# Adaptive-norm layer with two gated feed-forwards and a convolution-attention mixer

A Trainium2 kernel in Tile, and a series of changes to it. Each change is traced through the code, then its result is given.

The activations live transposed in SBUF as eight `x` tiles of 128 by 512, and two gated feed-forwards with a convolution and attention mixer between them add into these tiles before a final norm. `Weights` streams each weight unit through four `raw`, `whi` and `wlo` slots and splits it into a high and a low float32r part, and `mm3` multiplies with three matmuls. PSUM holds eight tags, `b0` to `b7`, of one slot and one 2 KiB bank each, which accumulators, norm rows and small reductions share in turn. The `Flow` queue decides only where in the traced code the delayed pieces stand. The framework tracks the accesses of each tile, adds all semaphores, and gives a slot to the next tile of a tag once the readers of the earlier one are done.

## The inputs

The reference program's inputs, by name, type and shape:

~~~text
x: float32 [1, 512, 1024]
c: float32 [1, 1024]
positions: int32 [1, 512]
w_ada: float32 [1, 1024, 9216]
b_ada: float32 [1, 9216]
g_ffn1: float32 [1, 1024]
w1_gate: float32 [1, 1024, 2816]
w1_up: float32 [1, 1024, 2816]
w1_down: float32 [1, 2816, 1024]
g_mix: float32 [1, 1024]
w_in: float32 [1, 1024, 2840]
conv_w: float32 [1, 3, 512]
cmp_pos_k: float32 [1, 32, 64]
cmp_pos_v: float32 [1, 32, 64]
w_cmpk1: float32 [1, 2048, 256]
w_cmpk2: float32 [1, 256, 64]
w_cmpv1: float32 [1, 2048, 256]
w_cmpv2: float32 [1, 256, 64]
g_out_conv: float32 [1, 512]
g_out_attn: float32 [1, 512]
w_out: float32 [1, 1024, 1024]
g_ffn2: float32 [1, 1024]
w2_gate: float32 [1, 1024, 2816]
w2_up: float32 [1, 1024, 2816]
w2_down: float32 [1, 2816, 1024]
g_final: float32 [1024]
~~~

## The kernel

This version passes the check below.

~~~python
import heapq
import math
from contextlib import ExitStack
import numpy as np
import concourse.bass as bass
import concourse.tile as tile
from concourse import mybir
from concourse._compat import with_exitstack
F32 = mybir.dt.float32
F32R = mybir.dt.float32r
BF16 = mybir.dt.bfloat16
I32 = mybir.dt.int32
AF = mybir.ActivationFunctionType
OP = mybir.AluOpType
AX = mybir.AxisListType
PSUM = bass.MemoryType.PSUM
P = 128
T = 512
D = 1024
DK = D // P
F = 2816
FK = F // P
FH = FK // 2
NB = T // P
HD = 64
NPAIR = 4
SCALE = HD ** -0.5
EPS = 1e-6
NEG = -1e30
NC_CMP = 31
UNIT = 1024
GRP = 3
TAU0, TAU = 9.0, 9.8
MAGIC = 1.5 * 2.0 ** 23
PI2_1 = 6.28125
PI2_2 = round((2 * math.pi - PI2_1) * 2 ** 21) / 2 ** 21
PI2_3 = 2 * math.pi - PI2_1 - PI2_2
_COLS = {}
_at = 0
for _n, _w in (("c", 8), ("g1", 8), ("b", 72), ("gm", 8), ("g2", 8), ("gf", 8), ("gc", 4), ("ga", 4),
               ("cw", 12), ("pk", 32), ("pv", 32), ("w2k", 128), ("w2v", 128)):
    _COLS[_n] = (_at, _w)
    _at += _w
N_COLS = _at
SOON = 88
_CON = {}
_at = 0
for _n, _w in (("ident", 128), ("one", 1), ("sel", 4), ("rot", 128), ("mask", 128), ("valid", 128), ("blk", 2),
               ("freq", 1), ("sgn", 1), ("isrot", 1), ("eps", 1), ("halfpi", 1)):
    _CON[_n] = (_at, _w)
    _at += _w
N_CON = _at
class Flow:
    def __init__(self):
        self.now, self.n, self.q, self.inside = 0.0, 0, [], False
    def at(self, delay, f, *args):
        self.n += 1
        heapq.heappush(self.q, (self.now + delay, self.n, f, args))
    def chain(self, *steps):
        (delay, f), rest = steps[0], steps[1:]
        def go():
            f()
            if rest:
                self.chain(*rest)
        self.at(delay, go)
    def tick(self, cost):
        self.now += cost
        if not self.inside:
            self.run(self.now)
    def run(self, until):
        self.inside = True
        while self.q and self.q[0][0] <= until:
            t, _, f, args = heapq.heappop(self.q)
            self.now = max(self.now, t)
            f(*args)
            until = max(until, self.now) if until < 1e9 else until
        self.inside = False
    def finish(self):
        self.run(1e12)
@with_exitstack
def tile_hymba_layer(ctx: ExitStack, tc: tile.TileContext, xT, pos, cols_d, con_d, wa0, wa1, f1a, f1b, f1d,
                     wia, wib, wiv, wc1, woa, wob, f2a, f2b, f2d, out):
    nc = tc.nc
    const = ctx.enter_context(tc.tile_pool(name="const", bufs=1))
    wp = ctx.enter_context(tc.tile_pool(name="wp", bufs=4))
    hp = ctx.enter_context(tc.tile_pool(name="hp", bufs=1))
    sp = ctx.enter_context(tc.tile_pool(name="sp", bufs=2))
    ps = ctx.enter_context(tc.tile_pool(name="ps", bufs=1, space=PSUM))
    flow = Flow()
    FULL = slice(0, T)
    HALVES = (slice(0, T // 2), slice(T // 2, T))
    def bank(i, shape=(P, T)):
        return ps.tile(list(shape), F32, name=f"b{i}")
    def mm(o, lhsT, rhs, start, stop):
        n = rhs.free_size()
        nc.tensor.matmul(o, lhsT, rhs, start=start, stop=stop)
        flow.tick(max(n / 2400, 0.085) if lhsT.dtype != F32 else max(n / 600, 0.2))
    def mm3(o, w, x_, start, stop):
        n = x_[0].free_size()
        nc.tensor.matmul(o, w[0], x_[0], start=start, stop=False)
        nc.tensor.matmul(o, w[0], x_[1], start=False, stop=False)
        nc.tensor.matmul(o, w[1], x_[0], start=False, stop=stop)
        flow.tick(3 * max(n / 2400, 0.09))
    def transpose(o, i, ident):
        nc.tensor.transpose(o, i, ident)
        flow.tick(0.109)
    class Weights:
        def __init__(self, units):
            self.units, self.raw, self.tiles = units, {}, {}
            self.loaded = self.made = self.used = self.freed = 0
            self.ahead = 3
        def load(self):
            src, n = self.units[self.loaded][0], self.units[self.loaded][0].shape[-1]
            w = wp.tile([P, UNIT], F32, name="raw")
            nc.sync.dma_start(w[:, :n], src)
            self.raw[self.loaded] = w
            self.loaded += 1
        def make(self):
            src, eng = self.units[self.made]
            n = src.shape[-1]
            w = self.raw.pop(self.made)
            hi = wp.tile([P, UNIT], F32R, name="whi")
            lo = wp.tile([P, UNIT], F32R, name="wlo")
            nc.scalar.activation(hi[:, :n], w[:, :n], AF.Copy)
            eng.tensor_sub(lo[:, :n], w[:, :n], hi[:, :n].bitcast(F32))
            self.tiles[self.made] = (hi, lo)
            self.made += 1
        def pump(self):
            while self.made < min(self.freed + 4, self.used + self.ahead, len(self.units)):
                if self.loaded <= self.made:
                    self.load()
                self.make()
            while self.loaded < min(self.made + 4, len(self.units)):
                self.load()
        def next(self, keep=False):
            if not keep:
                self.freed = self.used
            i = self.used
            self.used += 1
            self.pump()
            return self.tiles[i]
        def free(self, n):
            self.freed += n
            self.pump()
    DV, PO = nc.vector, nc.gpsimd
    def ffn_units(wa, wb, wd, first):
        u = [(wa[d], first) for d in range(DK)]
        u += [(wb[f - GRP, i], DV) for f in range(GRP, FH) for i in range(2)]
        u += [(wd[0, n], DV) for n in range(FH)]
        u += [(wb[f - GRP, i], DV) for f in range(FH, FK) for i in range(2)]
        return u + [(wd[1, n], DV) for n in range(FH)]
    FILL = ["cv", "q2", "ck"] + [f"c{n}" for n in range(5)] + ["q3"] + [f"c{n}" for n in range(5, 12)]
    mix_units = [(wia[d], PO if d > 3 else DV) for d in range(DK)] + [(wiv[u], PO) for u in range(3)]
    for f in FILL:
        if f in ("cv", "ck"):
            mix_units += [(wc1[int(f == "cv"), u], PO) for u in range(4)]
        else:
            mix_units += [(wib[int(f[1:]) - 2 if f[0] == "q" else 2 + int(f[1:])], PO)]
    mix_units += [(woa[k], PO) for k in range(DK)] + [(wob[d], DV) for d in range(3)]
    W = Weights(ffn_units(f1a, f1b, f1d, PO) + mix_units + ffn_units(f2a, f2b, f2d, DV))
    col = const.tile([P, N_COLS], F32, name="col")
    con = const.tile([P, N_CON], F32, name="con")
    nc.sync.dma_start(col[:, :SOON], cols_d[:, :SOON])
    x = [const.tile([P, T], F32, name=f"x{d}") for d in range(DK)]
    def cv(n, i=0, w=1):
        a = _COLS[n][0] + i
        return col[:, a:a + w]
    def kv(n, i=0, w=None):
        a, full = _CON[n]
        return con[:, a + i:a + i + (full if w is None else w)]
    def split(src, hi, lo):
        nc.scalar.activation(hi, src, AF.Copy)
        nc.vector.tensor_sub(lo, src, hi.bitcast(F32))
    def rsqrt(v, y, u):
        n = 3
        guess = float(0x5f3759df - (n << 23) - (1 << 31))
        nc.vector.tensor_scalar(y.bitcast(I32), v.bitcast(I32), -0.5, guess, op0=OP.mult, op1=OP.add)
        for i in range(n):
            s = -0.125 * (-2.0) ** i
            nc.vector.scalar_tensor_tensor(u, y, 1.0 / (s * s), y, op0=OP.mult, op1=OP.mult)
            nc.vector.tensor_mul(u, u, v)
            nc.vector.scalar_tensor_tensor(y, u, 3.0, y, op0=OP.subtract, op1=OP.mult)
    cact = const.tile([P, DK], F32, name="cact")
    nc.scalar.activation(cact, cv("c", 0, 8), AF.Silu)
    mod = const.tile([P, 9, DK], F32, name="mod")
    am = const.tile([P, 3, DK], F32, name="am")
    gb = const.tile([P, DK], F32, name="gb")
    nc.vector.scalar_tensor_tensor(gb, cv("b", 8, 8), 1.0, cv("g1", 0, 8), op0=OP.add, op1=OP.mult)
    g8 = {0: "g1", 1: "gm", 2: "g2"}
    class Norm:
        def __init__(self, banks):
            self.s = sp.tile([P, T], F32, name="ssum", bufs=1)
            self.banks, self.rb, self.first = banks, {}, set()
        def add(self, d, ts):
            q = sp.tile([P, T], F32, name="sq")
            new = ts.start not in self.first
            self.first.add(ts.start)
            if ts == FULL:
                self.first |= {h.start for h in HALVES}
            o = self.s if new else q
            nc.scalar.activation(o[:, ts], x[d][:, ts], AF.Square)
            if not new:
                nc.vector.tensor_add(self.s[:, ts], self.s[:, ts], q[:, ts])
        def stats(self, i, ts):
            nb = (ts.stop - ts.start) // P
            at = 0
            if i < len(self.banks):
                self.b = bank(self.banks[i])
            else:
                at = ts.start
            self.at = at
            v = sp.tile([P, 3, NB], F32, name="rstd")
            for t in range(nb):
                mm(self.b[:, at + t:at + t + 1], self.s[:, ts.start + t * P:ts.start + (t + 1) * P], kv("one"), True, True)
            nc.vector.tensor_scalar(v[:, 0, :nb], self.b[:, at:at + nb], 1.0 / D, EPS, op0=OP.mult, op1=OP.add)
            rsqrt(v[:, 0, :nb], v[:, 1, :nb], v[:, 2, :nb])
            self.r = v
        def rows(self, i, ts):
            nb = (ts.stop - ts.start) // P
            for t in range(nb):
                transpose(self.b[:, self.at + t * P:self.at + (t + 1) * P], self.r[:, 1, t:t + 1].to_broadcast([P, P]), kv("ident"))
            self.rb[i] = self.b[:, self.at:self.at + nb * P]
    hhi, hlo = {}, {}
    def build_h(s, d, ts, rb, between=lambda: None):
        if ts.start == 0:
            hhi[d] = hp.tile([P, T], F32R, name=f"hhi{d}")
            hlo[d] = hp.tile([P, T], F32R, name=f"hlo{d}")
        t = sp.tile([P, T], F32, name="tmp", bufs=3)[:, :ts.stop - ts.start]
        nc.vector.scalar_tensor_tensor(t, x[d][:, ts], am[:, s, d:d + 1], rb, op0=OP.mult, op1=OP.mult)
        sh = mod[:, 3 * s, d:d + 1]
        nc.scalar.activation(hhi[d][:, ts], t, AF.Identity, bias=sh)
        between()
        nc.vector.scalar_tensor_tensor(hlo[d][:, ts], t, sh, hhi[d][:, ts].bitcast(F32), op0=OP.add, op1=OP.subtract)
    def cols(w, j, n=P):
        return w[0][:, j * n:(j + 1) * n], w[1][:, j * n:(j + 1) * n]
    def h_of(d, ts=FULL):
        return hhi[d][:, ts], hlo[d][:, ts]
    def residual(d, a, gate, ts=FULL):
        nc.vector.scalar_tensor_tensor(x[d][:, ts], a[:, ts], gate, x[d][:, ts], op0=OP.mult, op1=OP.add)
    def in_halves(parts, norm):
        for i, ts in enumerate(HALVES):
            for d, f in parts:
                f(ts)
                norm.add(d, ts)
            flow.chain((1.7, lambda i=i, ts=ts: norm.stats(i, ts)), (3.2, lambda i=i, ts=ts: norm.rows(i, ts)))
    def first_group(s, norm):
        order = [(0, 0), (0, 1), (0, 2), (0, 3), (1, 0), (1, 1), (0, 4), (1, 2), (0, 5), (1, 3), (0, 6), (1, 4),
                 (0, 7), (1, 5), (1, 6), (1, 7)]
        accs, ws, built = {}, {}, 0
        for n, (i, d) in enumerate(order):
            while i not in norm.rb:
                assert flow.q
                flow.run(flow.q[0][0])
            while built < min(len(order), n + 3) and order[built][0] in norm.rb:
                j, e = order[built]
                build_h(s, e, HALVES[j], norm.rb[j])
                built += 1
            if i == 0:
                ws[d] = W.next(keep=d > 0)
            ts = HALVES[i]
            for j in range(6):
                if n == 0:
                    accs[j] = bank(j)
                mm3(accs[j][:, ts], cols(ws[d], j), h_of(d, ts), n == 0, n == len(order) - 1)
            if i == 1:
                W.free(1)
        return accs
    def project(a):
        w = W.next()
        for d in range(DK):
            mm3(a, cols(w, d), h_of(d), d == 0, d == DK - 1)
        return a
    def ffn(s, gp, accs, aside=lambda f: None):
        ghi, glo = {}, {}
        turn = [0]
        def acc():
            turn[0] += 1
            return bank((turn[0] - 1) % 6)
        def glu(f, pg, pu):
            sg = gp.tile([P, T], F32, name="sg", bufs=2)
            nc.scalar.activation(sg, pg, AF.Silu)
            g = sp.tile([P, T], F32, name="tmp", bufs=3)
            nc.vector.tensor_mul(g, sg, pu)
            ghi[f] = gp.tile([P, T], F32R, name="ghi", bufs=FH)
            glo[f] = gp.tile([P, T], F32R, name="glo", bufs=FH)
            split(g, ghi[f], glo[f])
        gate = [mod[:, 3 * s + 2, d:d + 1] for d in range(DK)]
        tiles = {}
        def part(half, d, a, ts, keep=False):
            for k in range(FH):
                u, j = divmod(d * FH + k, 8)
                if (half, u) not in tiles:
                    tiles[half, u] = W.next(keep)
                f = half * FH + k
                mm3(a[:, ts], cols(tiles[half, u], j), (ghi[f][:, ts], glo[f][:, ts]), k == 0, k == FH - 1)
            residual(d, a, gate[d], ts)
        for f in range(GRP):
            glu(f, accs[2 * f], accs[2 * f + 1])
        for f in range(GRP, FK):
            if f == FH:
                for d in range(DK):
                    part(0, d, acc(), FULL)
            pg = project(bank(6) if f == GRP else acc())
            pu = project(bank(7) if f == GRP else acc())
            glu(f, pg, pu)
            aside(f)
        norm = Norm((6, 7))
        for d in range(DK - 2):
            part(1, d, bank((d + 4) % 6), FULL)
            norm.add(d, FULL)
        a = {d: bank((d + 4) % 6) for d in (DK - 2, DK - 1)}
        in_halves([(d, lambda ts, d=d: part(1, d, a[d], ts, True)) for d in a], norm)
        return norm
    start = ctx.enter_context(ExitStack())
    ap = start.enter_context(tc.tile_pool(name="ap", bufs=2))
    wf = {}
    def load_first(d):
        wf[d] = ap.tile([P, DK, 2 * P], F32, name="wfirst", bufs=DK)
        nc.sync.dma_start(wf[d], wa0[d])
    norm = Norm((6,))
    load_first(0)
    for i, ts in enumerate(HALVES):
        for d in range(DK):
            nc.sync.dma_start(x[d][:, ts], xT[d][:, ts])
        if i == 0:
            nc.sync.dma_start(con[:, :P + 5], con_d[:, :P + 5])
    for d in range(DK):
        if d < 4:
            W.load()
        if d:
            load_first(d)
    nc.sync.dma_start(col[:, SOON:], cols_d[:, SOON:])
    nc.sync.dma_start(con[:, P + 5:], con_d[:, P + 5:])
    a_of = {}
    def ada_first(d):
        w = wf.pop(d)
        a_of[d] = a = ap.tile([P, 3, 2 * P], F32, name="afirst")
        for k in range(2):
            nc.scalar.activation(a[:, 1 + k], w[:, 6 + k], AF.Copy, scale=cact[:, 6 + k:7 + k])
        nc.gpsimd.tensor_add(a[:, 1], a[:, 1], a[:, 2])
        for k in range(6):
            o, sc = a[:, 0], cact[:, k:k + 1]
            if k < 1:
                nc.vector.tensor_scalar(o, w[:, k], sc, None, op0=OP.mult)
            else:
                nc.vector.scalar_tensor_tensor(o, w[:, k], sc, o, op0=OP.mult, op1=OP.add)
        nc.gpsimd.tensor_add(a[:, 0], a[:, 0], a[:, 1])
    def modulation(d):
        pc = bank(7, (P, 2))
        for i in range(2):
            mm(pc[:, i:i + 1], a_of[d][:, 0, i * P:(i + 1) * P], kv("one"), True, True)
        nc.scalar.activation(am[:, 0, d:d + 1], pc[:, 1:2], AF.Identity, scale=cv("g1", d), bias=gb[:, d:d + 1])
        nc.scalar.activation(mod[:, 0, d:d + 1], pc[:, 0:1], AF.Identity, bias=cv("b", d))
    ada_first(0)
    for i, ts in enumerate(HALVES):
        for d in range(DK):
            norm.add(d, ts)
        norm.stats(i, ts)
        norm.rows(i, ts)
        if i == 0:
            modulation(0)
    W.ahead = 1
    W.pump()
    accs = {j: bank(j) for j in range(6)}
    for d in range(DK):
        if d + 1 < DK:
            ada_first(d + 1)
        w = W.next()
        for i, ts in enumerate(HALVES):
            build_h(0, d, ts, norm.rb[i])
            for j in range(6):
                mm3(accs[j][:, ts], cols(w, j), h_of(d, ts), d == 0 and i == 0, d == DK - 1 and i == 1)
        if d + 1 < DK:
            modulation(d + 1)
    W.ahead = 3
    start.close()
    order = [2, 4, 3, 5, 7, 6, 8]
    ada_acc = [None]
    aq_exit = ExitStack()
    aq = aq_exit.enter_context(tc.tile_pool(name="aq", bufs=2))
    aw = {}
    AHEAD = 4
    def ada_load(n):
        if n < 7 * DK:
            aw[n] = aq.tile([P, D], F32, name="araw", bufs=AHEAD)
            nc.sync.dma_start(aw[n], wa1[n // DK, n % DK])
    def ada_step(n):
        i, k = divmod(n, DK)
        w = aw.pop(n)
        if k == 0:
            ada_acc[0] = aq.tile([P, D], F32, name="adaacc")
            nc.vector.tensor_scalar(ada_acc[0], w, cact[:, 0:1], None, op0=OP.mult)
        else:
            a = ada_acc[0]
            nc.vector.scalar_tensor_tensor(a, w, cact[:, k:k + 1], a, op0=OP.mult, op1=OP.add)
        ada_load(n + AHEAD)
        if k < DK - 1:
            return
        a, m, pc = ada_acc[0], order[i], bank(7, (P, DK))
        def reduce(d):
            mm(pc[:, d:d + 1], a[:, d * P:(d + 1) * P], kv("one"), True, True)
            if d < DK - 1:
                return
            nc.vector.tensor_add(mod[:, m], pc, cv("b", m * 8, 8))
            s, r = divmod(m, 3)
            if r == 1:
                nc.vector.scalar_tensor_tensor(am[:, s], mod[:, m], 1.0, cv(g8[s], 0, 8), op0=OP.add, op1=OP.mult)
            elif r == 2 and s != 1:
                nc.vector.tensor_scalar(mod[:, m], mod[:, m], 0.5, None, op0=OP.mult)
        for d in range(DK):
            flow.at(14.0 + 1.5 * d, reduce, d)
    ctab = const.tile([P, T], F32, name="ctab")
    stab = const.tile([P, T], F32, name="stab")
    def rope_tables():
        pi = aq.tile([P, T], I32, name="posi", bufs=1)
        nc.sync.dma_start(pi, bass.AP(tensor=pos.tensor, offset=pos.offset, ap=[[0, P], [1, T]]))
        yield
        ang, k, kh = ctab, stab, aq.tile([P, T], F32, name="kh", bufs=1)
        nc.vector.tensor_copy(kh, pi)
        nc.vector.tensor_scalar(ang, kh, kv("freq"), None, op0=OP.mult)
        yield
        nc.vector.tensor_scalar(k, ang, 1.0 / (2 * math.pi), MAGIC, op0=OP.mult, op1=OP.add)
        nc.vector.tensor_scalar(k, k, MAGIC, None, op0=OP.subtract)
        yield
        nc.vector.tensor_scalar(kh, k, MAGIC * 4096, None, op0=OP.add)
        nc.vector.tensor_scalar(kh, kh, MAGIC * 4096, None, op0=OP.subtract)
        yield
        nc.vector.tensor_sub(k, k, kh)
        for c in (PI2_1, PI2_2, PI2_3):
            nc.vector.scalar_tensor_tensor(ang, kh, -c, ang, op0=OP.mult, op1=OP.add)
            nc.vector.scalar_tensor_tensor(ang, k, -c, ang, op0=OP.mult, op1=OP.add)
            yield
        nc.vector.tensor_scalar(ang, ang, 3.1415925, -3.1415925, op0=OP.min, op1=OP.max)
        nc.scalar.activation(stab, ang, AF.Sin)
        nc.vector.scalar_tensor_tensor(ang, ang, -1.0, ang, op0=OP.mult, op1=OP.max)
        yield
        nc.vector.tensor_scalar(stab, stab, kv("sgn"), None, op0=OP.mult)
        nc.scalar.activation(ctab, ang, AF.Sin, scale=-1.0, bias=kv("halfpi"))
        yield
        nc.vector.tensor_scalar(ctab, ctab, 1.0, kv("isrot"), op0=OP.subtract, op1=OP.mult)
        nc.vector.tensor_scalar(ctab, ctab, 1.0, None, op0=OP.add)
    tables = rope_tables()
    def aside1(f):
        for n in range((f - GRP) * 3, min((f - GRP) * 3 + 3, 7 * DK)):
            ada_step(n)
        if f >= FH - 3:
            next(tables, None)
    for n in range(AHEAD):
        ada_load(n)
    with tc.tile_pool(name="g0", bufs=1) as gp:
        norm = ffn(0, gp, accs, aside1)
    aq_exit.close()
    with ExitStack() as mixer:
        mx = mixer.enter_context(tc.tile_pool(name="mx", bufs=1))
        pa = mixer.enter_context(tc.tile_pool(name="pa", bufs=1))
        early = ExitStack()
        me = early.enter_context(tc.tile_pool(name="me", bufs=1))
        LO_, HI_ = slice(0, HD), slice(HD, P)
        ident = kv("ident")
        accs = first_group(1, norm)
        identb = mx.tile([P, P], BF16, name="identb")
        maskb = mx.tile([P, P], BF16, name="maskb")
        nc.gpsimd.tensor_copy(identb, ident)
        nc.gpsimd.tensor_copy(maskb, kv("mask"))
        Vh = mx.tile([P, NB, 2, 3 * HD], F32R, name="Vh")
        Vl = mx.tile([P, NB, 2, 3 * HD], F32R, name="Vl")
        for v in (Vh, Vl):
            nc.gpsimd.memset(v[:, :, :, HD:2 * HD].bitcast(F32), 0.0)
        G = mx.tile([P, NB, 24], F32, name="G")
        valid = kv("valid").rearrange("p (t n) -> p t n", t=NB)
        vneg = mx.tile([P, NB, 32], F32, name="vneg")
        nc.gpsimd.tensor_scalar(vneg, valid, 1.0, -NEG, op0=OP.subtract, op1=OP.mult)
        vcb = mx.tile([64, P], F32, name="vcb")
        nc.gpsimd.memset(vcb, 0.0)
        kcst = [mx.tile([P, 32], F32R, name=f"kcst{g}") for g in range(2)]
        kclo = [mx.tile([P, 32], F32R, name=f"kclo{g}") for g in range(2)]
        for g in range(2):
            nc.gpsimd.memset(kclo[g].bitcast(F32), 0.0)
        zp = None
        side = [0]
        def aux(shape=(P, T)):
            side[0] += 1
            return bank(4 + side[0] % 2, shape)
        def rope_raw(a):
            r = (me if zp is None else zp).tile([P, T], F32, name="raw_r", bufs=5 if zp is None else 1)
            nc.scalar.activation(r, a, AF.Copy)
            return r
        def rotate(r, then, pool=None):
            o = me.tile([P, T], F32, name="kc") if pool else pa.tile([P, T], F32, name="rope", bufs=2)
            nc.gpsimd.tensor_mul(o, r, ctab)
            def go():
                pr = aux()
                mm(pr, kv("rot"), r, True, True)
                t = sp.tile([P, T], F32, name="tmp", bufs=3)
                nc.vector.tensor_mul(t, pr, stab)
                nc.vector.tensor_add(o, o, t)
                then(o)
            return go
        def keys(src, st, lo):
            for g, h in enumerate((LO_, HI_)):
                nc.scalar.activation(st[g][LO_], src[h], AF.Copy)
                nc.scalar.activation(st[g][HI_], src[h], AF.Copy)
                nc.vector.tensor_sub(lo[g][h], src[h], st[g][h].bitcast(F32))
        K, Q = {}, {}
        def key_stack(b):
            def then(o):
                st = [mx.tile([P, T], F32R, name=f"ks{b}{g}") for g in range(2)]
                lo = mx.tile([P, T], F32R, name=f"kl{b}")
                keys(o, st, (lo, lo))
                K[b] = (st, lo)
            return then
        def query_stack(c):
            def then(o):
                Q[c] = []
                for g, (h, other) in enumerate(((LO_, HI_), (HI_, LO_))):
                    q = mx.tile([P, T], F32R, name=f"qs{g}", bufs=3)
                    nc.scalar.activation(q[h], o[h], AF.Copy)
                    nc.vector.tensor_sub(q[other], o[h], q[h].bitcast(F32))
                    Q[c].append(q)
            return then
        def blocks(src, pn, eng):
            b = me.tile([P, 16, 2, 32], F32, name="blk")
            nc.gpsimd.memset(b[:, :, :, NC_CMP:], 0.0)
            for g in range(2):
                for par in range(2):
                    o = b[par * HD:(par + 1) * HD, :, g, :NC_CMP]
                    a0 = _COLS[pn][0] + par * 16
                    pe = col[g * HD:(g + 1) * HD, a0:a0 + 16]
                    s_ = src[g * HD:(g + 1) * HD, :]
                    i0 = bass.AP(tensor=s_.tensor, offset=s_.offset + par,
                                 ap=[list(s_.ap[0]), [2, 16], [16, NC_CMP]])
                    eng.tensor_add(o, i0, pe[:, :, None].to_broadcast([HD, 16, NC_CMP]))
            hi = me.tile([P, 16, 64], F32R, name="blkh")
            lo = me.tile([P, 16, 64], F32R, name="blkl")
            split(b.rearrange("p a g n -> p a (g n)"), hi, lo)
            return hi, lo
        def hidden(parts, o, then):
            hi, lo = parts
            for u in range(4):
                w = W.next()
                for j in range(4):
                    i = u * 4 + j
                    c = cols(w, j, 256)
                    mm3(o, (hi[:, i, :], lo[:, i, :]), c, i == 0, i == 15)
            th = me.tile([64, 256], F32, name="th")
            nc.scalar.activation(th, o, AF.Tanh, scale=0.5)
            nc.vector.tensor_scalar(th, th, 0.5, 0.5, op0=OP.mult, op1=OP.add)
            h = me.tile([64, 256], F32, name="hid")
            nc.vector.tensor_mul(h, o, th)
            hT = me.tile([P, 2, 64], F32, name="hT")
            def turned():
                pt = aux((P, 2, 64))
                for j in range(2):
                    transpose(pt[:, j], h[:, j * P:(j + 1) * P], ident[:64, :64])
                nc.vector.tensor_copy(hT, pt)
            flow.chain((1.6, turned), (1.0, lambda: then(hT)))
        w2v = cv("w2v", 0, 128).rearrange("p (k d) -> p k d", k=2)
        w2k = cv("w2k", 0, 128).rearrange("p (k d) -> p k d", k=2)
        def values_done(hT):
            pv = aux()
            for j in range(2):
                mm(pv[:64, :HD], hT[:, j], w2v[:, j], j == 0, j == 1)
            for g in range(2):
                nc.vector.tensor_copy(vcb[g * 32:(g + 1) * 32, g * HD:(g + 1) * HD], pv[g * 32:(g + 1) * 32, :HD])
        def keys_done(hT):
            pk = aux()
            for g in range(2):
                for j in range(2):
                    mm(pk[g * HD:(g + 1) * HD, :32], w2k[:, j], hT[:, j, g * 32:(g + 1) * 32], j == 0, j == 1)
            keys(pk[:, :32], kcst, kclo)
        kb, vb = {}, {}
        r_ks, r_q0 = rope_raw(accs[0]), rope_raw(accs[1])
        flow.at(0.4, rotate(r_ks, key_stack(0)))
        flow.at(2.2, rotate(r_q0, query_stack(0)))
        r_kw, r_kc, r_q1 = (rope_raw(accs[j]) for j in (3, 4, 5))
        vb["v"] = blocks(accs[2], "pv", nc.vector)
        def rest_kw():
            rotate(r_kw, key_stack(1))()
            flow.at(2.0, rest_kc)
        def rest_kc():
            def done(o):
                kb["o"] = o
            rotate(r_kc, done, me)()
            flow.at(2.0, lambda: rotate(r_q1, query_stack(1))())
        flow.at(6.5, rest_kw)
        def ends(v, t):
            return bass.AP(tensor=v.tensor, offset=v.offset + t * 6 * HD,
                           ap=[list(v.ap[0]), [3 * HD, 2], [2 * HD, 2], [1, HD]])
        wv = [W.next(keep=u > 0) for u in range(3)]
        for t in range(NB):
            a = bank((6, 0)[t % 2])
            o = a[:, :280]
            tt = slice(t * P, (t + 1) * P)
            for d in range(DK):
                u, j = divmod(d, 3)
                mm3(o, h_of(d, tt), cols(wv[u], j, 280), d == 0, d == DK - 1)
            av = a[:, :256].rearrange("p (b g d) -> p b g d", b=2, g=2)
            nc.scalar.activation(ends(Vh, t), av, AF.Copy)
            nc.vector.tensor_sub(ends(Vl, t), av, ends(Vh, t).bitcast(F32))
            nc.scalar.activation(G[:, t], a[:, 256:280], AF.Exp, scale=-1.0)
        nc.vector.tensor_scalar(G, G, 1.0, None, op0=OP.add)
        nc.vector.reciprocal(G, G)
        def compressed(c):
            a = aux((P, NB, 2, 32))
            for t in range(NB):
                tt = slice(t * P, (t + 1) * P)
                for g in range(2):
                    mm(a[:, t, g], Q[c][g][:, tt], kcst[g], True, False)
                    mm(a[:, t, g], Q[c][g][:, tt], kclo[g], False, True)
            e = pa.tile([P, NB, 2, 32], F32, name="ecmp")
            nc.vector.tensor_add(e, a, vneg[:, :, None, :].to_broadcast([P, NB, 2, 32]))
            m = sp.tile([P, NB, 2], F32, name="mc")
            nc.vector.tensor_reduce(m, e, axis=AX.X, op=OP.max)
            nc.vector.tensor_sub(e, e, m[:, :, :, None].to_broadcast([P, NB, 2, 32]))
            nc.scalar.activation(e, e, AF.Exp, scale=SCALE)
            def scaled():
                nc.vector.tensor_reduce(m, e, axis=AX.X, op=OP.add)
                nc.vector.reciprocal(m, m)
                g0 = bass.AP(tensor=G.tensor, offset=G.offset + 3 * c, ap=[list(G.ap[0]), [24, NB], [12, 2]])
                nc.vector.tensor_mul(m, m, g0)
                nc.vector.tensor_mul(e, e, m[:, :, :, None].to_broadcast([P, NB, 2, 32]))
                nc.gpsimd.tensor_mul(e, e, valid[:, :, None, :].to_broadcast([P, NB, 2, 32]))
            def turned():
                pt = aux()
                for t in range(NB):
                    transpose(pt[:64, t * P:(t + 1) * P], e[:, t].rearrange("p a b -> p (a b)"), ident)
                PcT[c] = pa.tile([64, T], F32, name="PcT", bufs=1)
                nc.scalar.activation(PcT[c], pt[:64], AF.Copy)
            flow.chain((0.8, scaled), (3.2, turned))
        PcT, O, Z, yhi, ylo = {}, {}, {}, {}, {}
        def group_norm(y, gcol, n):
            q = sp.tile([P, T], F32, name="sq")
            nc.scalar.activation(q, y, AF.Square)
            v = sp.tile([P, 3, NB, 2], F32, name="rgn")
            def stats():
                pc = aux((P, NB, 2))
                for t in range(NB):
                    mm(pc[:, t], q[:, t * P:(t + 1) * P], kv("blk"), True, True)
                nc.vector.tensor_scalar(v[:, 0], pc, EPS, None, op0=OP.add)
                rsqrt(v[:, 0], v[:, 1], v[:, 2])
            def rows():
                rx = pa.tile([P, NB, 2, HD], F32, name="rx")
                nc.scalar.activation(rx, v[:, 1, :, :, None].to_broadcast([P, NB, 2, HD]), AF.Copy)
                def go():
                    rb = aux()
                    for t in range(NB):
                        transpose(rb[:, t * P:(t + 1) * P], rx[:, t].rearrange("p a b -> p (a b)"), ident)
                    nc.vector.scalar_tensor_tensor(y, y, gcol, rb, op0=OP.mult, op1=OP.mult)
                    Z[n] = y
                flow.at(0.7, go)
            flow.chain((0.8, stats), (3.0, rows))
        def scores(n):
            c, s, b = n // 4, n // 2 % 2, n % 2
            hs = (LO_, HI_)[s]
            (st, lo), q = K[b], Q[c][s]
            m = sp.tile([P, NB], F32, name="mx4")
            su = sp.tile([P, NB], F32, name="su4")
            A, Pr = {}, {}
            low = None
            for t in (3, 2, 1, 0):
                w = (t + 1) * P
                tt = slice(t * P, w)
                if t:
                    low = bank(4 - t)
                A[t] = a = low[:, :w] if t else low[:, 2 * P:3 * P]
                mm(a, q[:, tt], st[s][:, :w], True, False)
                mm(a, q[hs, tt], lo[hs, :w], False, False)
                mm(a[:, t * P:], identb, maskb, False, True)
            for t in (3, 2, 1, 0):
                nc.vector.tensor_reduce(m[:, t:t + 1], A[t], axis=AX.X, op=OP.max)
            nc.vector.tensor_scalar(m, m, -SCALE, None, op0=OP.mult)
            for t in (3, 2, 1, 0):
                Pr[t] = pa.tile([P, (t + 1) * P], F32, name=f"P{t}")
                nc.scalar.activation(Pr[t], A[t], AF.Exp, scale=SCALE, bias=m[:, t:t + 1],
                                     accum_out=su[:, t:t + 1])
            def scaled():
                nc.vector.reciprocal(su, su)
                nc.vector.tensor_mul(su, su, G[:, :, (s * 4 + c) * 3 + 1 + b])
                for t in (3, 2, 1, 0):
                    eng = nc.vector if t == 3 else nc.gpsimd
                    eng.tensor_scalar(Pr[t], Pr[t], su[:, t:t + 1], 0.0, op0=OP.mult, op1=OP.add)
            def turned(kbs):
                pt = aux()
                w = 0
                for k in kbs:
                    for t in range(k, NB):
                        transpose(pt[:, w:w + P], Pr[t][:, k * P:(k + 1) * P], ident)
                        w += P
                ph = pa.tile([P, T], F32R, name="PTh", bufs=3)
                pl = pa.tile([P, T], F32R, name="PTl", bufs=3)
                split(pt[:, :w], ph[:, :w], pl[:, :w])
                def values():
                    if (s, b, kbs[0]) == (0, 0, 0):
                        O["p", c] = bank(6)
                    at = 0
                    for k in kbs:
                        w = T - k * P
                        vs = slice(s * HD, s * HD + P)
                        mm3(O["p", c][:, k * P:], (Vh[:, k, b, vs], Vl[:, k, b, vs]), (ph[:, at:at + w], pl[:, at:at + w]),
                            (s, b, k) == (0, 0, 0), False)
                        at += w
                    if kbs[-1] == NB - 1:
                        O[n] = O["p", c]
                    if kbs[-1] == NB - 1 and n % 4 == 3:
                        flow.at(0.6, close_pair, c)
                flow.at(2.0, values)
                if kbs[-1] == NB - 1 and n < 15:
                    flow.at(max(0.0, start_of[0] + (n + 1) * TAU - flow.now), scores, n + 1)
            flow.chain((2.6, scaled), (2.4, lambda: turned((0,))), (0.8, lambda: turned((1,))),
                       (0.8, lambda: turned((2, 3))))
            if n % 4 == 3:
                flow.at(1.0, compressed, c)
        def close_pair(c):
            mm(O["p", c], vcb, PcT[c], False, True)
            y = zp.tile([P, T], F32, name=f"z{4 + c}")
            nc.scalar.activation(y, O["p", c], AF.Copy)
            group_norm(y, cv("ga", c), 4 + c)
        start_of = [flow.now + TAU0]
        flow.at(TAU0, scores, 0)
        conv = {}
        mmb = [0]
        for f in FILL:
            mmb[0] += 1
            a = bank((7, 0)[mmb[0] % 2])
            if f in ("cv", "ck"):
                hidden(vb["v"] if f == "cv" else kb["k"], a[:64, :256], values_done if f == "cv" else keys_done)
                if f == "cv":
                    while "o" not in kb:
                        flow.run(flow.q[0][0])
                    kb["k"] = blocks(kb["o"], "pk", nc.gpsimd)
                continue
            if f[0] == "q":
                project(a)
                flow.at(1.0, rotate(rope_raw(a), query_stack(int(f[1]))))
                continue
            if zp is None:
                flow.run(flow.now + 4)
                early.close()
                zp = mixer.enter_context(tc.tile_pool(name="zp", bufs=1))
                U = zp.tile([P, T + 2], F32, name="U")
                nc.vector.memset(U[:, 0:2], 0.0)
            j, i = divmod(int(f[1:]), 3)
            project(a)
            if i == 0:
                conv["c"] = zp.tile([P, T], F32, name="ccx")
                nc.scalar.activation(conv["c"], a, AF.Copy)
            elif i == 1:
                nc.vector.tensor_mul(U[:, 2:], conv["c"], a)
                conv["v"] = v = zp.tile([P, T], F32, name=f"z{j}")
                nc.vector.tensor_scalar(v, U[:, 0:T], cv("cw", j), None, op0=OP.mult)
                for k in (1, 2):
                    nc.vector.scalar_tensor_tensor(v, U[:, k:k + T], cv("cw", 4 * k + j), v, op0=OP.mult, op1=OP.add)
            else:
                nc.vector.tensor_mul(conv["v"], conv["v"], a)
                group_norm(conv["v"], cv("gc", j), j)
        def operands(n):
            while n not in Z:
                flow.run(flow.q[0][0])
            yhi[n] = hp.tile([P, T], F32R, name=f"hhi{n}")
            ylo[n] = hp.tile([P, T], F32R, name=f"hlo{n}")
            split(Z[n], yhi[n], ylo[n])
        KORD = (0, 1, 2, 4, 5, 6, 7, 3)
        gate = [mod[:, 5, d:d + 1] for d in range(DK)]
        norm = Norm((6, 7))
        operands(KORD[0])
        operands(KORD[1])
        while 15 not in O:
            flow.run(flow.q[0][0])
        accs = [bank(i) for i in (0, 7, 1, 2, 3)]
        for i, k in enumerate(KORD):
            if i + 2 < DK:
                operands(KORD[i + 2])
            w = W.next()
            for d in range(5):
                mm3(accs[d], cols(w, d), (yhi[k], ylo[k]), i == 0, i == DK - 1)
        flow.finish()
        for d in range(5):
            residual(d, accs[d], gate[d])
            norm.add(d, FULL)
        def mixed(d, a, w, ts):
            for i, k in enumerate(KORD):
                mm3(a[:, ts], cols(w, i), (yhi[k][:, ts], ylo[k][:, ts]), i == 0, i == DK - 1)
            residual(d, a, gate[d], ts)
        mixed(5, bank(0), W.next(), FULL)
        norm.add(5, FULL)
        last = [(6, bank(4), W.next()), (7, bank(5), W.next(keep=True))]
        in_halves([(d, lambda ts, d=d, a=a, w=w: mixed(d, a, w, ts)) for d, a, w in last], norm)
    accs = first_group(2, norm)
    with tc.tile_pool(name="g2", bufs=1) as gp:
        norm = ffn(2, gp, accs)
        flow.finish()
        for i, ts in enumerate(HALVES):
            for d in range(DK):
                o = sp.tile([P, T // 2], F32, name="tmp", bufs=3)
                nc.vector.scalar_tensor_tensor(o, x[d][:, ts], cv("gf", d), norm.rb[i], op0=OP.mult, op1=OP.mult)
                nc.sync.dma_start(out[d][:, ts], o)
def _ffn_layout(wg, wu, wd):
    g = wg.reshape(DK, P, FK, P)
    u = wu.reshape(DK, P, FK, P)
    gu = np.stack([g, u], axis=3)
    first = gu[:, :, :GRP].reshape(DK, P, GRP * 2 * P)
    rest = gu[:, :, GRP:].transpose(2, 3, 1, 0, 4).reshape(FK - GRP, 2, P, DK * P)
    dn = wd.reshape(2, FH, P, DK, P)
    dn = dn.transpose(0, 3, 1, 2, 4).reshape(2, DK * FH // 8, 8, P, P)
    dn = dn.transpose(0, 1, 3, 2, 4).reshape(2, DK * FH // 8, P, 8 * P)
    return first, rest, dn
def _layout(i):
    a = {k: np.asarray(v) for k, v in i.items()}
    r = {}
    r["xT"] = a["x"][0].T.reshape(DK, P, T)
    r["pos"] = a["positions"].reshape(T)
    def vec(v):
        return v.reshape(-1, P).T
    perm = np.concatenate([np.r_[c * HD:(c + 1) * HD, (c + 4) * HD:(c + 5) * HD] for c in range(NPAIR)])
    def pose(p):
        q = p.reshape(16, 2, HD).transpose(2, 1, 0).reshape(HD, 32)
        return np.concatenate([q, q])
    def w2(w):
        return w.reshape(2, P, HD).transpose(1, 0, 2).reshape(P, 2 * HD)
    cw = a["conv_w"][0].reshape(3 * 4, P).T
    r["cols"] = np.concatenate([
        vec(a["c"][0]), vec(a["g_ffn1"][0]), vec(a["b_ada"][0]), vec(a["g_mix"][0]), vec(a["g_ffn2"][0]),
        vec(a["g_final"]), vec(a["g_out_conv"][0]), vec(a["g_out_attn"][0][perm]), cw,
        pose(a["cmp_pos_k"][0]), pose(a["cmp_pos_v"][0]), w2(a["w_cmpk2"][0]), w2(a["w_cmpv2"][0])], axis=1)
    con = np.zeros((P, N_CON), np.float32)
    def put(n, v):
        s, w = _CON[n]
        con[:, s:s + w] = v
    p = np.arange(P)
    put("ident", np.eye(P, dtype=np.float32))
    rot = np.zeros((P, P), np.float32)
    freq = np.zeros((P, 1), np.float32)
    sgn = np.zeros((P, 1), np.float32)
    fr = np.power(np.float32(500000.0), np.float32(-2.0) * np.arange(8, dtype=np.float32) / np.float32(16))
    for b in (0, HD):
        for d in range(8):
            rot[b + d + 8, b + d] = 1.0
            rot[b + d, b + d + 8] = 1.0
            freq[b + d] = freq[b + d + 8] = fr[d]
            sgn[b + d], sgn[b + d + 8] = -1.0, 1.0
    put("rot", rot)
    put("freq", freq)
    put("sgn", sgn)
    put("isrot", np.abs(sgn))
    put("mask", np.where(p[None, :] > p[:, None], np.float32(NEG), np.float32(0)))
    t = (np.arange(NB)[None, :] * P + p[:, None])[:, :, None]
    n = np.arange(32)[None, None, :]
    put("valid", ((n * 16 + 31 <= t) & (n < NC_CMP)).astype(np.float32).reshape(P, NB * 32))
    put("blk", (p[:, None] // HD == np.arange(2)[None, :]).astype(np.float32) / np.float32(HD))
    put("one", 1.0)
    put("sel", (p[:, None] == 32 * np.arange(4)[None, :]).astype(np.float32))
    put("eps", EPS)
    put("halfpi", np.float32(math.pi / 2))
    r["con"] = con
    wa = a["w_ada"][0]
    first = wa.reshape(DK, P, 9, DK, P)[:, :, :2]
    r["wa0"] = first.transpose(3, 1, 0, 2, 4).reshape(DK, P, DK, 2 * P)
    r["wa1"] = wa.reshape(DK, P, 9, D)[:, :, [2, 4, 3, 5, 7, 6, 8]].transpose(2, 0, 1, 3)
    r["f1a"], r["f1b"], r["f1d"] = _ffn_layout(a["w1_gate"][0], a["w1_up"][0], a["w1_down"][0])
    r["f2a"], r["f2b"], r["f2d"] = _ffn_layout(a["w2_gate"][0], a["w2_up"][0], a["w2_down"][0])
    wi = a["w_in"][0]
    q0 = 3 * 512
    k0 = q0 + 512
    wq = wi[:, q0:k0][:, perm]
    kcol = {m: wi[:, k0 + j * P:k0 + (j + 1) * P] for j, m in enumerate(("kc", "vc", "ks", "vs", "kw", "vw"))}
    fa = np.concatenate([kcol["ks"], wq[:, :P], kcol["vc"], kcol["kw"], kcol["kc"], wq[:, P:2 * P]], axis=1)
    r["wia"] = fa.reshape(DK, P, 6 * P)
    parts = [wq[:, 2 * P:3 * P], wq[:, 3 * P:]]
    for j in range(4):
        for m in (1, 2, 0):
            parts.append(wi[:, m * 512 + j * P:m * 512 + (j + 1) * P])
    r["wib"] = np.stack([w.reshape(DK, P, P).transpose(1, 0, 2).reshape(P, DK * P) for w in parts])
    wv = np.concatenate([kcol["vs"], kcol["vw"], wi[:, k0 + 6 * P:]], axis=1)
    wv = wv.reshape(DK, P, 280)
    r["wiv"] = np.stack([wv[[u, min(u + 1, DK - 1), min(u + 2, DK - 1)]].transpose(1, 0, 2).reshape(P, 3 * 280)
                         for u in (0, 3, 6)])
    r["wc1"] = np.stack([a[n][0].reshape(4, 4, P, 256).transpose(0, 2, 1, 3).reshape(4, P, 1024)
                         for n in ("w_cmpk1", "w_cmpv1")])
    wo = a["w_out"][0]
    wo = np.concatenate([wo[:512], wo[512:][perm]], axis=0).reshape(DK, P, DK, P)
    wo = wo[[0, 1, 2, 4, 5, 6, 7, 3]]
    r["woa"] = wo[:, :, :5].reshape(DK, P, 5 * P)
    r["wob"] = wo[:, :, 5:].transpose(2, 1, 0, 3).reshape(3, P, D)
    return r
_NAMES = ["xT", "pos", "cols", "con", "wa0", "wa1", "f1a", "f1b", "f1d", "wia", "wib", "wiv", "wc1", "woa", "wob",
          "f2a", "f2b", "f2d"]
def kernel(**inputs):
    import concourse.bacc as _bacc
    import concourse.tile as _tile
    from concourse import mybir as _mybir
    from concourse.bass_utils import run_bass_kernel_spmd as _run
    laid = _layout(inputs)
    nc = _bacc.Bacc("TRN2", target_bir_lowering=False, num_devices=1)
    arrays, args = {}, []
    for name in _NAMES:
        v = np.ascontiguousarray(laid[name])
        arrays[f"in_{name}_dram"] = v
        args.append(nc.dram_tensor(f"in_{name}_dram", v.shape, _mybir.dt.from_np(v.dtype),
                                   kind="ExternalInput").ap())
    args.append(nc.dram_tensor("out_0_dram", (DK, P, T), F32, kind="ExternalOutput").ap())
    with _tile.TileContext(nc) as tc:
        tile_hymba_layer(tc, *args)
    r = _run(nc, [arrays], core_ids=[0])
    o = r.results[0]["out_0_dram"]
    return np.ascontiguousarray(o.reshape(D, T).T).reshape(1, T, D)
~~~

## The check

Each version is built for the chip and then run in the instruction-level simulator with its race detector on. The run must end, and the outputs must be finite and agree with the reference within bounds. A version can fail by a data race (a PSUM bank conflict among them), a semaphore race, a deadlock, NaN or inf, wrong values, a read of memory that it has not written, or a refusal by the build. The simulator fills memory that was never written with NaN and refuses most reads of bytes that still belong to an earlier tile. Tile gives a tile its slot at its first write; tiles of one tag take their slots in the order in which the code first writes them, while other ready work may be reordered; a deadlock over slots is found when the kernel is built.

## Change 1, to the kernel above

~~~diff
--- before.py
+++ after.py
@@ -819,7 +819,7 @@
         return w.reshape(2, P, HD).transpose(1, 0, 2).reshape(P, 2 * HD)
     cw = a["conv_w"][0].reshape(3 * 4, P).T
     r["cols"] = np.concatenate([
-        vec(a["c"][0]), vec(a["g_ffn1"][0]), vec(a["b_ada"][0]), vec(a["g_mix"][0]), vec(a["g_ffn2"][0]),
+        vec(a["c"][0]), vec(a["b_ada"][0]), vec(a["g_ffn1"][0]), vec(a["g_mix"][0]), vec(a["g_ffn2"][0]),
         vec(a["g_final"]), vec(a["g_out_conv"][0]), vec(a["g_out_attn"][0][perm]), cw,
         pose(a["cmp_pos_k"][0]), pose(a["cmp_pos_v"][0]), w2(a["w_cmpk2"][0]), w2(a["w_cmpv2"][0])], axis=1)
     con = np.zeros((P, N_CON), np.float32)
@@ -848,7 +848,6 @@
     put("valid", ((n * 16 + 31 <= t) & (n < NC_CMP)).astype(np.float32).reshape(P, NB * 32))
     put("blk", (p[:, None] // HD == np.arange(2)[None, :]).astype(np.float32) / np.float32(HD))
     put("one", 1.0)
-    put("sel", (p[:, None] == 32 * np.arange(4)[None, :]).astype(np.float32))
     put("eps", EPS)
     put("halfpi", np.float32(math.pi / 2))
     r["con"] = con
~~~

The change packs `b_ada` ahead of `g_ffn1` when the host builds `r["cols"]`, and stops filling the `sel` columns of `con`. Two things are to be checked: whether the order of vectors in `r["cols"]` matches the offsets in `_COLS` by which `cv` finds `g1` and `b`, and whether no instruction depends on the values in the `sel` columns of `con`.

`_COLS` puts `c` at columns 0 to 7, `g1` at 8 to 15, `b` at 16 to 87 and `gm` from 88, and `cv` slices `col` by these offsets. The host now concatenates 8 columns of `c`, 72 of `b_ada` and 8 of `g_ffn1`, so the bias fills columns 8 to 79 and the gain 80 to 87. `cv("g1", d)` therefore returns bias columns 0 to 7. `cv("b", m * 8, 8)` starts at column 16 + 8m, which holds bias column 8m + 8. Vectors m = 0 to 7 get the bias of m + 1, and m = 8 gets `g_ffn1`.

The `con` array starts as `np.zeros((P, N_CON), np.float32)`, and `_CON` still reserves four columns for `sel`. `kv` is called with `ident`, `one`, `rot`, `mask`, `valid`, `blk`, `freq`, `sgn`, `isrot` and `halfpi`, so the zeros in `sel` reach no compute operand.

The first place decides. `gb`, `modulation` and `ada_step` build `am` and `mod` from the wrong vectors, and the scales, shifts and gates of all three sublayers are finite but wrong.

Verdict: it gives wrong values.

Result: the version gave wrong values.

~~~text
output 0 (1, 512, 1024): relative error 1.415e+00 (under 2e-2 is asked for); farthest at (0, 11, 337): -27.10649871826172 for 53.314353942871094
~~~

## Change 2, to the kernel above

~~~diff
--- before.py
+++ after.py
@@ -30,6 +30,7 @@
 NC_CMP = 31
 UNIT = 1024
 GRP = 3
+DEBUG = False
 TAU0, TAU = 9.0, 9.8
 MAGIC = 1.5 * 2.0 ** 23
 PI2_1 = 6.28125
@@ -191,8 +192,8 @@
         def __init__(self, banks):
             self.s = sp.tile([P, T], F32, name="ssum", bufs=1)
             self.banks, self.rb, self.first = banks, {}, set()
-        def add(self, d, ts):
-            q = sp.tile([P, T], F32, name="sq")
+        def add(self, d, ts, pool=None):
+            q = (sp if pool is None else pool).tile([P, T], F32, name="sq")
             new = ts.start not in self.first
             self.first.add(ts.start)
             if ts == FULL:
@@ -203,23 +204,18 @@
                 nc.vector.tensor_add(self.s[:, ts], self.s[:, ts], q[:, ts])
         def stats(self, i, ts):
             nb = (ts.stop - ts.start) // P
-            at = 0
-            if i < len(self.banks):
-                self.b = bank(self.banks[i])
-            else:
-                at = ts.start
-            self.at = at
+            self.b = bank(self.banks[i])
             v = sp.tile([P, 3, NB], F32, name="rstd")
             for t in range(nb):
-                mm(self.b[:, at + t:at + t + 1], self.s[:, ts.start + t * P:ts.start + (t + 1) * P], kv("one"), True, True)
-            nc.vector.tensor_scalar(v[:, 0, :nb], self.b[:, at:at + nb], 1.0 / D, EPS, op0=OP.mult, op1=OP.add)
+                mm(self.b[:, t:t + 1], self.s[:, ts.start + t * P:ts.start + (t + 1) * P], kv("one"), True, True)
+            nc.vector.tensor_scalar(v[:, 0, :nb], self.b[:, :nb], 1.0 / D, EPS, op0=OP.mult, op1=OP.add)
             rsqrt(v[:, 0, :nb], v[:, 1, :nb], v[:, 2, :nb])
             self.r = v
         def rows(self, i, ts):
             nb = (ts.stop - ts.start) // P
             for t in range(nb):
-                transpose(self.b[:, self.at + t * P:self.at + (t + 1) * P], self.r[:, 1, t:t + 1].to_broadcast([P, P]), kv("ident"))
-            self.rb[i] = self.b[:, self.at:self.at + nb * P]
+                transpose(self.b[:, t * P:(t + 1) * P], self.r[:, 1, t:t + 1].to_broadcast([P, P]), kv("ident"))
+            self.rb[i] = self.b[:, :nb * P]
     hhi, hlo = {}, {}
     def build_h(s, d, ts, rb, between=lambda: None):
         if ts.start == 0:
@@ -317,7 +313,7 @@
     def load_first(d):
         wf[d] = ap.tile([P, DK, 2 * P], F32, name="wfirst", bufs=DK)
         nc.sync.dma_start(wf[d], wa0[d])
-    norm = Norm((6,))
+    norm = Norm((6, 6))
     load_first(0)
     for i, ts in enumerate(HALVES):
         for d in range(DK):
@@ -351,27 +347,50 @@
             mm(pc[:, i:i + 1], a_of[d][:, 0, i * P:(i + 1) * P], kv("one"), True, True)
         nc.scalar.activation(am[:, 0, d:d + 1], pc[:, 1:2], AF.Identity, scale=cv("g1", d), bias=gb[:, d:d + 1])
         nc.scalar.activation(mod[:, 0, d:d + 1], pc[:, 0:1], AF.Identity, bias=cv("b", d))
+    A, B = HALVES
+    rb = ap.tile([P, T], F32, name="rb0", bufs=1)
+    W.ahead = 1
+    def inverse(i):
+        norm.rows(i, HALVES[i])
+        nc.scalar.activation(rb[:, HALVES[i]], norm.rb[i], AF.Copy)
+    def products(d, ts, at=None):
+        for j in range(6):
+            if j == 3 and at is not None and at < DK:
+                modulation(at)
+            mm3(accs[j][:, ts], cols(ws[d], j), h_of(d, ts), d == 0 and ts.start == 0, d == DK - 1)
     ada_first(0)
-    for i, ts in enumerate(HALVES):
-        for d in range(DK):
-            norm.add(d, ts)
-        norm.stats(i, ts)
-        norm.rows(i, ts)
-        if i == 0:
-            modulation(0)
-    W.ahead = 1
-    W.pump()
+    for d in range(DK):
+        norm.add(d, A, ap)
+    norm.stats(0, A)
+    modulation(0)
+    inverse(0)
+    ws = {0: W.next()}
     accs = {j: bank(j) for j in range(6)}
+    build_h(0, 0, A, rb[:, A])
     for d in range(DK):
-        if d + 1 < DK:
-            ada_first(d + 1)
-        w = W.next()
-        for i, ts in enumerate(HALVES):
-            build_h(0, d, ts, norm.rb[i])
-            for j in range(6):
-                mm3(accs[j][:, ts], cols(w, j), h_of(d, ts), d == 0 and i == 0, d == DK - 1 and i == 1)
-        if d + 1 < DK:
-            modulation(d + 1)
+        norm.add(d, B, ap)
+    ada_first(1)
+    products(0, A)
+    norm.stats(1, B)
+    modulation(1)
+    inverse(1)
+    ws[1] = W.next(keep=True)
+    build_h(0, 1, A, rb[:, A])
+    build_h(0, 0, B, rb[:, B])
+    ada_first(2)
+    products(1, A)
+    build_h(0, 1, B, rb[:, B])
+    products(0, B, 2)
+    ada_first(3)
+    W.free(1)
+    products(1, B)
+    W.free(1)
+    for d in range(2, DK):
+        ws[d] = W.next()
+        build_h(0, d, FULL, rb)
+        if d + 2 < DK:
+            ada_first(d + 2)
+        products(d, FULL, d + 1)
     W.ahead = 3
     start.close()
     order = [2, 4, 3, 5, 7, 6, 8]
~~~

The change reworks the opening: it interleaves the first norm's halves with the first products, copies each inverse row into `rb`, and gives both halves bank 6. Two things are to be checked: whether every read of the first half's `b6` tile precedes the second half's first write there, and whether each `accs[j][:, B]` starts from cleared written-bits although its first matmul has `start` false.

The first half's `b6` tile is written by the matmuls of `norm.stats(0, A)` and the transposes of `norm.rows`, which fill columns 0 to 255. Its readers are the `tensor_scalar` in `stats` and `nc.scalar.activation(rb[:, HALVES[i]], norm.rb[i], AF.Copy)` in `inverse(0)`. Every `build_h` of the opening reads the SBUF tile `rb` instead. `norm.stats(1, B)` is traced after `inverse(0)`, and its first matmul is the next first write of tag `b6`. It waits for that copy, and the copy needs only earlier work, so the one slot passes on without a circle.

Each `accs[j]` is 512 fp32 per partition, one bank. Its first matmul, in `products(0, A)`, has `start` true. The Trainium skill's page "PSUM — Partial Sum Buffer" states that such a matmul clears the written-bits of the whole bank in the quadrants it writes, here all four. Columns A are then set, and columns B stay clear. `products(0, B)` comes later on the same tile, and same-bank accesses stay in order. Its first matmul overwrites B, and all later ones add.

Verdict: it passes the check.

Result: the version passed the check.

## Change 3, on top of change 2

This one passes the check and is taken as given; a later change starts from it.

~~~diff
--- before.py
+++ after.py
@@ -30,7 +30,6 @@
 NC_CMP = 31
 UNIT = 1024
 GRP = 3
-DEBUG = False
 TAU0, TAU = 9.0, 9.8
 MAGIC = 1.5 * 2.0 ** 23
 PI2_1 = 6.28125
~~~

## Change 4, to the kernel above

~~~diff
--- before.py
+++ after.py
@@ -81,6 +81,7 @@
 def tile_hymba_layer(ctx: ExitStack, tc: tile.TileContext, xT, pos, cols_d, con_d, wa0, wa1, f1a, f1b, f1d,
                      wia, wib, wiv, wc1, woa, wob, f2a, f2b, f2d, out):
     nc = tc.nc
+    pass
     const = ctx.enter_context(tc.tile_pool(name="const", bufs=1))
     wp = ctx.enter_context(tc.tile_pool(name="wp", bufs=4))
     hp = ctx.enter_context(tc.tile_pool(name="hp", bufs=1))
@@ -160,8 +161,12 @@
     W = Weights(ffn_units(f1a, f1b, f1d, PO) + mix_units + ffn_units(f2a, f2b, f2d, DV))
     col = const.tile([P, N_COLS], F32, name="col")
     con = const.tile([P, N_CON], F32, name="con")
-    nc.sync.dma_start(col[:, :SOON], cols_d[:, :SOON])
+    nc.sync.dma_start(col, cols_d)
     x = [const.tile([P, T], F32, name=f"x{d}") for d in range(DK)]
+    for d in range(DK):
+        (nc.scalar if d % 2 else nc.sync).dma_start(x[d], xT[d])
+        if d == 0:
+            nc.scalar.dma_start(con, con_d)
     def cv(n, i=0, w=1):
         a = _COLS[n][0] + i
         return col[:, a:a + w]
~~~

The change loads all of `col`, `x` and `con` at the start, on the `nc.sync` and `nc.scalar` queues, and leaves the later loads of those tiles in place. Two things are to be checked: whether the later loads write the same values to the same bytes as the early ones, and whether each repeated write is ordered against the earlier DMA and the readers of its tile.

The early transfers fill `col` from `cols_d`, `con` from `con_d` and each `x[d]` from `xT[d]`. The later ones copy `cols_d[:, SOON:]` to `col[:, SOON:]`, the two parts of `con_d` on either side of column `P + 5` to the same columns of `con`, and `xT[d][:, ts]` to `x[d][:, ts]`. Source and destination carry the same slice each time, so every byte receives the value that it already had.

Each of these tiles has its own tag in `const`, and a second write stays in the same slot. The Trainium skill's page "DMA: Bandwidth & Descriptors" states that only a completion semaphore orders two transfers, on one queue or on two. The framework records the write after write and adds that wait, also where `x[1]` goes from `nc.scalar` to `nc.sync`.

The readers fall on one side. `cact` and `gb` read `col` columns within 0 to 31, and the repeat starts at 88. The first reader of `x` is the `AF.Square` in `norm.add`, and the first of `con` is `kv("one")` in `stats`. Both are traced after the repeats and wait for them.

Verdict: it passes the check.

Result: the version passed the check.

## Change 5, on top of change 3

~~~diff
--- before.py
+++ after.py
@@ -81,6 +81,7 @@
 def tile_hymba_layer(ctx: ExitStack, tc: tile.TileContext, xT, pos, cols_d, con_d, wa0, wa1, f1a, f1b, f1d,
                      wia, wib, wiv, wc1, woa, wob, f2a, f2b, f2d, out):
     nc = tc.nc
+    pass
     const = ctx.enter_context(tc.tile_pool(name="const", bufs=1))
     wp = ctx.enter_context(tc.tile_pool(name="wp", bufs=4))
     hp = ctx.enter_context(tc.tile_pool(name="hp", bufs=1))
@@ -160,8 +161,12 @@
     W = Weights(ffn_units(f1a, f1b, f1d, PO) + mix_units + ffn_units(f2a, f2b, f2d, DV))
     col = const.tile([P, N_COLS], F32, name="col")
     con = const.tile([P, N_CON], F32, name="con")
-    nc.sync.dma_start(col[:, :SOON], cols_d[:, :SOON])
+    nc.sync.dma_start(col, cols_d)
     x = [const.tile([P, T], F32, name=f"x{d}") for d in range(DK)]
+    for d in range(DK):
+        (nc.scalar if d % 2 else nc.sync).dma_start(x[d], xT[d])
+        if d == 0:
+            nc.scalar.dma_start(con, con_d)
     def cv(n, i=0, w=1):
         a = _COLS[n][0] + i
         return col[:, a:a + w]
~~~

The change loads `col`, `x` and `con` whole at the start, on the `nc.sync` and `nc.scalar` queues, while the later loads of the same tiles remain. Two things are to be checked: whether each repeated write to `x`, `col` and `con` is ordered against the earlier DMA and all readers, and whether both loads bring identical values to the same bytes.

`x[d]`, `col` and `con` each own one tile in `const`, so a repeated write enters the same slot. Odd `x[d]` and `con` come first through `nc.scalar` and again through `nc.sync`; the rest use `nc.sync` twice. The Trainium skill's page "DMA: Bandwidth & Descriptors" states that a shared queue does not order two transfers and a completion semaphore does. The framework tracks the write after write on each tile and emits that wait for both cases.

On the reading side, `cact` and `gb` use `col` columns within 0 to 31, while the repeat covers columns from `SOON`, 88. The `AF.Square` of `norm.add(d, A, ap)` is the first reader of `x`, and `kv("one")` in `norm.stats(0, A)` is the first of `con`. Both are traced after all repeated loads and wait for them.

The values match because each repeat names one slice on both sides: `[:, SOON:]` for `col`, `[:, :P + 5]` and `[:, P + 5:]` for `con`, and `[:, ts]` for `x[d]` and `xT[d]`. Each byte gets the same element of the same DRAM tensor twice.

Verdict: it passes the check.

Result: the version passed the check.

## Change 6, to the kernel above

~~~diff
--- before.py
+++ after.py
@@ -81,6 +81,7 @@
 def tile_hymba_layer(ctx: ExitStack, tc: tile.TileContext, xT, pos, cols_d, con_d, wa0, wa1, f1a, f1b, f1d,
                      wia, wib, wiv, wc1, woa, wob, f2a, f2b, f2d, out):
     nc = tc.nc
+    pass
     const = ctx.enter_context(tc.tile_pool(name="const", bufs=1))
     wp = ctx.enter_context(tc.tile_pool(name="wp", bufs=4))
     hp = ctx.enter_context(tc.tile_pool(name="hp", bufs=1))
@@ -203,23 +204,18 @@
                 nc.vector.tensor_add(self.s[:, ts], self.s[:, ts], q[:, ts])
         def stats(self, i, ts):
             nb = (ts.stop - ts.start) // P
-            at = 0
-            if i < len(self.banks):
-                self.b = bank(self.banks[i])
-            else:
-                at = ts.start
-            self.at = at
+            self.b = bank(self.banks[i])
             v = sp.tile([P, 3, NB], F32, name="rstd")
             for t in range(nb):
-                mm(self.b[:, at + t:at + t + 1], self.s[:, ts.start + t * P:ts.start + (t + 1) * P], kv("one"), True, True)
-            nc.vector.tensor_scalar(v[:, 0, :nb], self.b[:, at:at + nb], 1.0 / D, EPS, op0=OP.mult, op1=OP.add)
+                mm(self.b[:, t:t + 1], self.s[:, ts.start + t * P:ts.start + (t + 1) * P], kv("one"), True, True)
+            nc.vector.tensor_scalar(v[:, 0, :nb], self.b[:, :nb], 1.0 / D, EPS, op0=OP.mult, op1=OP.add)
             rsqrt(v[:, 0, :nb], v[:, 1, :nb], v[:, 2, :nb])
             self.r = v
         def rows(self, i, ts):
             nb = (ts.stop - ts.start) // P
             for t in range(nb):
-                transpose(self.b[:, self.at + t * P:self.at + (t + 1) * P], self.r[:, 1, t:t + 1].to_broadcast([P, P]), kv("ident"))
-            self.rb[i] = self.b[:, self.at:self.at + nb * P]
+                transpose(self.b[:, t * P:(t + 1) * P], self.r[:, 1, t:t + 1].to_broadcast([P, P]), kv("ident"))
+            self.rb[i] = self.b[:, :nb * P]
     hhi, hlo = {}, {}
     def build_h(s, d, ts, rb, between=lambda: None):
         if ts.start == 0:
@@ -317,7 +313,7 @@
     def load_first(d):
         wf[d] = ap.tile([P, DK, 2 * P], F32, name="wfirst", bufs=DK)
         nc.sync.dma_start(wf[d], wa0[d])
-    norm = Norm((6,))
+    norm = Norm((6, 7))
     load_first(0)
     for i, ts in enumerate(HALVES):
         for d in range(DK):
@@ -334,13 +330,13 @@
     a_of = {}
     def ada_first(d):
         w = wf.pop(d)
-        a_of[d] = a = ap.tile([P, 3, 2 * P], F32, name="afirst")
+        a = ap.tile([P, 4, 2 * P], F32, name="afirst")
+        a_of[d] = a
         for k in range(2):
-            nc.scalar.activation(a[:, 1 + k], w[:, 6 + k], AF.Copy, scale=cact[:, 6 + k:7 + k])
-        nc.gpsimd.tensor_add(a[:, 1], a[:, 1], a[:, 2])
+            nc.scalar.activation(a[:, 2 + k], w[:, 6 + k], AF.Copy, scale=cact[:, 6 + k:7 + k])
         for k in range(6):
-            o, sc = a[:, 0], cact[:, k:k + 1]
-            if k < 1:
+            o, sc = a[:, k % 2], cact[:, k:k + 1]
+            if k < 2:
                 nc.vector.tensor_scalar(o, w[:, k], sc, None, op0=OP.mult)
             else:
                 nc.vector.scalar_tensor_tensor(o, w[:, k], sc, o, op0=OP.mult, op1=OP.add)
@@ -819,7 +815,7 @@
         return w.reshape(2, P, HD).transpose(1, 0, 2).reshape(P, 2 * HD)
     cw = a["conv_w"][0].reshape(3 * 4, P).T
     r["cols"] = np.concatenate([
-        vec(a["c"][0]), vec(a["g_ffn1"][0]), vec(a["b_ada"][0]), vec(a["g_mix"][0]), vec(a["g_ffn2"][0]),
+        vec(a["c"][0]), vec(a["b_ada"][0]), vec(a["g_ffn1"][0]), vec(a["g_mix"][0]), vec(a["g_ffn2"][0]),
         vec(a["g_final"]), vec(a["g_out_conv"][0]), vec(a["g_out_attn"][0][perm]), cw,
         pose(a["cmp_pos_k"][0]), pose(a["cmp_pos_v"][0]), w2(a["w_cmpk2"][0]), w2(a["w_cmpv2"][0])], axis=1)
     con = np.zeros((P, N_CON), np.float32)
@@ -848,7 +844,6 @@
     put("valid", ((n * 16 + 31 <= t) & (n < NC_CMP)).astype(np.float32).reshape(P, NB * 32))
     put("blk", (p[:, None] // HD == np.arange(2)[None, :]).astype(np.float32) / np.float32(HD))
     put("one", 1.0)
-    put("sel", (p[:, None] == 32 * np.arange(4)[None, :]).astype(np.float32))
     put("eps", EPS)
     put("halfpi", np.float32(math.pi / 2))
     r["con"] = con
~~~

The change gives the opening `Norm` banks 6 and 7 without column offsets, splits the sums in `ada_first` over four slots, reorders `r["cols"]`, and drops the `sel` fill. Two things are to be checked: whether `b7` can serve each `modulation(d + 1)` while `norm.rb[1]` has readers to come, and whether all eight products reach the `a[:, 0]` that `modulation` reads.

`stats(1, ts)` of the opening writes a `b7` tile, and `norm.rb[1]` stays a view of it for the `build_h` reads of d = 0 to 7. The tag has one slot. `modulation(1)`, at the end of trip 0, needs that slot for the first matmul into `pc`. Trip 1's `build_h` needs `am[:, 0, 1:2]`, which `modulation(1)` writes from `pc`, and the slot is released only after trip 7. The matmul waits for the slot, the slot for seven reads, and the reads for the matmul. `ada_first(3)` then waits too, since d = 1 and 2 hold both `afirst` slots.

In `ada_first`, `a[:, 0]` sums k = 0, 2, 4 and `a[:, 1]` sums k = 1, 3, 5, while `a[:, 2]` and `a[:, 3]` hold k = 6 and 7. The one remaining `tensor_add` joins slots 0 and 1, so `modulation` would read six of eight products.

The new order in `r["cols"]` is a further fault, since `cv("g1", d)` would return bias columns. Both of these spoil values only when the kernel runs. The slot circle is met first, while the kernel is built.

Verdict: it deadlocks.

Result: the version deadlocked.

~~~text
DeadlockException: Deadlock detected!
Tile b7_303 (needed by I-304, InstMatmult from kernel.py::97) is waiting for a slot of tag 'b7' (without tag= or offset=, a tile's tag is its name) of pool 'ps' (bufs=1); all of that tag's slots are held by b7_212.
Tile afirst_375 (needed by I-376, InstActivation from kernel.py::336) is waiting for a slot of tag 'afirst' (without tag= or offset=, a tile's tag is its name) of pool 'ap' (bufs=2); all of that tag's slots are held by afirst_241, afirst_308.
Tile whi_519 (needed by I-521, InstActivation from kernel.py::125) is waiting for a slot of tag 'whi' (without tag= or offset=, a tile's tag is its name) of pool 'wp' (bufs=4); all of that tag's slots are held by whi_251, whi_318, whi_385, whi_452.
[cut]
~~~
